# A change to a kernel

A Trainium2 kernel in Tile. Each change is traced through the code before it is run; then its result is given, and at the end why.

## The reference

~~~python
import numpy as np
def setup_inputs():
    n_experts, capacity, hidden, expert_hidden = 8, 256, 512, 2048
    return {
        "x": np.random.randn(n_experts, capacity, hidden).astype(np.float32),
        "w1": np.random.randn(n_experts, hidden, expert_hidden).astype(np.float32),
        "w2": np.random.randn(n_experts, expert_hidden, hidden).astype(np.float32),
        "b1": np.random.randn(n_experts, expert_hidden).astype(np.float32),
        "b2": np.random.randn(n_experts, hidden).astype(np.float32),
    }
def reference(x: np.ndarray, w1: np.ndarray, w2: np.ndarray,
              b1: np.ndarray, b2: np.ndarray) -> np.ndarray:
    h = np.matmul(x, w1) + b1[:, np.newaxis, :]
    h = np.maximum(h, 0)
    return (np.matmul(h, w2) + b2[:, np.newaxis, :]).astype(np.float32)
import numpy as _np_drawn
_drawn = setup_inputs
def setup_inputs():
    _np_drawn.random.seed(5911908)
    return _drawn()
~~~

## The kernel

This version passes the check below.

~~~python
from contextlib import ExitStack
import concourse.bass as bass
import concourse.tile as tile
from concourse import bass_utils, mybir
from concourse._compat import with_exitstack
@with_exitstack
def kernel_body(
    ctx: ExitStack,
    tc: tile.TileContext,
    x: bass.AP,
    w1: bass.AP,
    w2: bass.AP,
    b1: bass.AP,
    b2: bass.AP,
    out: bass.AP,
):
    nc = tc.nc
    fp32 = mybir.dt.float32
    fp16 = mybir.dt.float16
    relu = mybir.ActivationFunctionType.Relu
    PE = mybir.EngineType.PE
    E, T, H = x.shape
    M = w1.shape[2]
    P = 128
    nTB = T // P
    nKC = H // P
    nJ = M // P
    half = nJ // 2
    FIRST = 12
    B = 32
    nB = P // B
    LAG = 3
    NW = 3
    NPH = 4
    GROUPS = {0: 4, 4: 2}
    HALVED = (E - 2, E - 1)
    X_LOADS = {2: 2, 4: 4}
    group_of = {first + i: (first, n) for first, n in GROUPS.items() for i in range(n)}
    def sbuf(name, shape, dtype):
        return ctx.enter_context(nc.sbuf_tensor(name, shape, dtype))
    def sem(name):
        return ctx.enter_context(nc.semaphore(name=name))
    ones1 = sbuf("ones1", [1, P], fp16)
    warm = sbuf("warm", [1, P], fp16)
    b2_sb = sbuf("b2_sb", [1, (LAG + E) * H], fp16)
    b1_rows = sbuf("b1_rows", [E * nB, M // nB], fp32)
    b1T = sbuf("b1T", [P, nJ * B + nB - 1], fp32)
    w1_sb = sbuf("w1_sb", [P, NW * nKC * M], fp16)
    w2_sb = sbuf("w2_sb", [P, NW * nJ * H], fp16)
    xT = sbuf("xT", [P, 2 * nKC * T], fp16)
    hT = sbuf("hT", [P, (LAG + 1) * nJ * T], fp16)
    x32 = [sbuf(f"x32_{e}", [P, nTB, H], fp32) for e in range(2)]
    x16 = {}
    for e in range(2):
        x16[e] = (sbuf(f"x_{e}", [P, nTB, H], fp16), 0, nTB)
    x_group = {}
    for first, n in X_LOADS.items():
        R = n * T // P
        x_group[first] = sbuf(f"x_{first}", [P, R, H], fp16)
        for i in range(n):
            x16[first + i] = (x_group[first], i * (P // n), R)
    results = {}
    for first, n in GROUPS.items():
        t = sbuf(f"out_{first}", [P, n * nTB, H], fp32)
        for i in range(n):
            results[first + i] = t
    results[E - 2], results[E - 1] = x32
    ph = ctx.enter_context(nc.psum_tensor("ph", [P, NPH, H], fp32))
    po = ctx.enter_context(nc.psum_tensor("po", [P, 2 * nTB * H], fp32))
    landed = {}
    def load(engine, key, **kw):
        landed[key] = sem(f"d_{key}")
        engine.dma_start(**kw).then_inc(landed[key], 16)
    s_b1 = sem("b1T")
    s_xT = sem("xT")
    s_ph = sem("ph")
    s_credit = sem("ph_free")
    s_po = sem("po")
    s_out = [sem(f"out{tb}") for tb in range(nTB)]
    s_go = sem("weights")
    s_last = sem("last_stores")
    nc.vector.sem_inc(s_last, 16 * len(HALVED))
    def transposes(e):
        t, p0, R = x16[e]
        n = R // nTB
        if e >= 2:
            first = max(f for f in X_LOADS if f <= e)
            nc.vector.wait_ge(landed[f"x{first}"], 16)
            nc.vector.wait_ge(s_ph, nJ * (e - 1))
        mine = xT[:, e % 2 * nKC * T : (e % 2 + 1) * nKC * T].rearrange("p (kc t) -> p kc t", kc=nKC)
        last = None
        for g in range(T // R // B):
            src = t[p0 + B * g : p0 + B * (g + 1)]
            for b in range(nB):
                block = src[:, :, b * (H // nB) : (b + 1) * (H // nB)].rearrange(
                    "p (n tb) (i kc) -> p tb kc n i", tb=nTB, kc=nKC)
                dst = mine[b * B : (b + 1) * B].rearrange(
                    "p kc (tb g i n) -> p tb g kc n i", tb=nTB, i=B, n=n)
                if n == 1:
                    last = nc.vector.transpose(out=dst[:, :, g, :, 0, :], in_=block[:, :, :, 0, :])
                    continue
                for tb in range(nTB):
                    last = nc.vector.transpose(out=dst[:, tb, g], in_=block[:, tb])
        return last
    nc.vector.memset(ones1[:], 1.0)
    tc.keep_in_program_order(nc.scalar.activation(out=warm[:], in_=ones1[:], func=relu))
    tc.keep_in_program_order(nc.scalar.dma_start(
        out=b1_rows[:], in_=b1.rearrange("e (b i) -> (e b) i", b=nB)))
    for e in range(2):
        nc.sync.dma_start(out=x32[e][:], in_=x[e].rearrange("(p tb) h -> p tb h", tb=nTB))
    nc.vector.tensor_copy(out=x16[0][0][:], in_=x32[0][:])
    transposes(0)
    tc.keep_in_program_order(nc.scalar.copy(out=x16[1][0][:], in_=x32[1][:]))
    section = ctx.enter_context(ExitStack())
    by_hand = section.enter_context(tc.tile_critical(
        sync_engine=mybir.EngineType.SP, no_gpsimd_drain=True))
    def load_x(first):
        n = X_LOADS[first]
        R = n * T // P
        load(nc.gpsimd, f"x{first}", out=x_group[first][:],
             in_=x[first : first + n].rearrange("e (p r) h -> (e p) r h", r=R))
    def load_w1(e):
        if e >= NW:
            nc.gpsimd.wait_ge(s_ph, nJ * (e - NW + 1))
        at = e % NW * nKC * M
        load(nc.gpsimd, f"w1_{e}",
             out=w1_sb[:, at : at + nKC * M].rearrange("p (kc m) -> p kc m", kc=nKC),
             in_=w1[e].rearrange("(p kc) m -> p kc m", kc=nKC))
    def load_w2(e):
        if e >= NW:
            nc.gpsimd.wait_ge(s_po, nTB * (e - NW + 1))
        dst = w2_sb[:, e % NW * nJ * H : (e % NW + 1) * nJ * H].rearrange("p (j h) -> p j h", j=nJ)
        src = w2[e].rearrange("(p j) h -> p j h", j=nJ)
        cuts = (0, FIRST, nJ) if e in HALVED else (0, nJ)
        for lo, hi in zip(cuts, cuts[1:]):
            load(nc.gpsimd, f"w2_{e}_{lo}", out=dst[:, lo:hi], in_=src[:, lo:hi])
    def flush(first):
        n = GROUPS[first]
        for tb in range(nTB):
            nc.gpsimd.wait_ge(s_out[tb], first + n)
        load(nc.gpsimd, f"out{first}", in_=results[first][:],
             out=out[first : first + n].rearrange("e (p r) h -> (e p) r h", r=n * nTB))
    load_w1(0)
    load(nc.gpsimd, "b2", out=b2_sb[:, LAG * H :],
         in_=b2.rearrange("e h -> (e h)").rearrange("(o f) -> o f", o=1))
    for s in range(1, E + LAG - 1):
        if s < E:
            if s in X_LOADS:
                load_x(s)
            load_w1(s)
        if s >= LAG:
            load_w2(s - LAG)
    load_w2(E - 1)
    tc.wait_critical_data_deps()
    for first in GROUPS:
        flush(first)
    nc.vector.sem_inc(s_last, -16 * len(HALVED))
    nc.vector.sem_inc(s_xT, 1)
    for b in range(nB):
        turned = nc.vector.transpose(
            out=b1T[b * B : (b + 1) * B, nB - 1 - b : nB - 1 - b + nJ * B],
            in_=b1_rows[:].rearrange("r (i j) -> r j i", j=nJ),
        )
    turned.then_inc(s_b1, 1)
    def evict(e, tb):
        engine = nc.vector if tb else nc.scalar
        copy = nc.vector.tensor_copy if tb else nc.scalar.copy
        first, n = group_of.get(e, (e, 1))
        rows = P // n
        at = (e - first) * rows
        engine.wait_ge(s_po, nTB * e + tb + 1)
        for k in range(n):
            bank = (e % 2 * nTB + tb) * H
            last = copy(out=results[e][at : at + rows, k * nTB + tb, :],
                        in_=po[k * rows : (k + 1) * rows, bank : bank + H])
        last.then_inc(s_out[tb], 1)
    for s in range(E + LAG):
        if s + 1 < E:
            transposes(s + 1).then_inc(s_xT, 1)
        if s >= LAG:
            evict(s - LAG, 1)
    nc.scalar.wait_ge(s_b1, 1)
    for s in range(E + LAG):
        if s < E:
            split = group_of.get(s, (s, 1))[1]
            if s > LAG:
                nc.scalar.wait_ge(s_po, nTB * (s - LAG))
            for j in range(nJ):
                mine = hT[:, s % (LAG + 1) * nJ * T : (s % (LAG + 1) + 1) * nJ * T]
                bias_at = j * B + s * nB + nB - 1
                nc.scalar.wait_ge(s_ph, nJ * s + j + 1)
                nc.scalar.activation(
                    out=mine.rearrange("p (tb j k i) -> p j tb k i", tb=nTB, j=nJ, k=split)[:, j],
                    in_=ph[:, j % NPH, 0:T].rearrange("p (tb i k) -> p tb k i", tb=nTB, k=split),
                    func=relu,
                    bias=b1T[:, bias_at : bias_at + 1],
                    scale=1.0,
                ).then_inc(s_credit, 1)
        if s >= LAG:
            evict(s - LAG, 0)
    for first in GROUPS:
        nc.scalar.wait_ge(landed[f"out{first}"], 16)
    def go(key, n=1):
        nc.sync.wait_ge(landed[key], 16)
        nc.sync.sem_inc(s_go, n)
    def store(e, p0, p1, engine):
        dst = out[e].rearrange("(p r) h -> p r h", r=nTB)
        engine.dma_start(out=dst[p0:p1], in_=results[e][p0:p1]).then_inc(s_last, 16)
    for s in range(E + LAG):
        if s == 0:
            nc.sync.wait_ge(landed["b2"], 16)
        if s < E:
            nc.sync.wait_ge(s_xT, s + 1)
            go(f"w1_{s}")
        e = s - LAG
        if e >= 2:
            for tb in range(nTB):
                nc.sync.wait_ge(s_out[tb], e - 1)
        if e >= 0 and e not in HALVED:
            go(f"w2_{e}_0", 2 * nTB)
        elif e == E - 2:
            go(f"w2_{e}_0")
            go(f"w2_{e}_{FIRST}", 2 * nTB - 1)
        elif e == E - 1:
            go(f"w2_{e}_0")
            for tb in range(nTB):
                nc.sync.wait_ge(s_out[tb], e)
            store(E - 2, 0, P, nc.sync)
            go(f"w2_{e}_{FIRST}", 2 * nTB - 1)
    for tb in range(nTB):
        nc.sync.wait_ge(s_out[tb], E)
    store(E - 1, 0, P, nc.sync)
    nc.tensor.sem_inc(s_credit, NPH)
    def take(s, n=1):
        nc.tensor.wait_ge(s, n).then_inc(s, -n)
    def at(value, most):
        return nc.tensor.snap(value.with_bounds(min_val=0, max_val=most))
    with nc.Fori(0, E + LAG, 1, engines=[PE]) as s:
        nc.tensor.wait_ge(s_credit, NPH)
        w_at = at(s % NW * (nKC * M), (NW - 1) * nKC * M)
        with nc.tensor.If(s < E):
            x_at = at(s % 2 * (nKC * T), nKC * T)
            take(s_go)
            with nc.Fori(w_at, w_at + nJ, half, engines=[PE]) as w_from:
                w_from = w_from.with_bounds(min_val=0, max_val=(NW - 1) * nKC * M + half)
                for j in range(half):
                    for kc in range(nKC):
                        last = nc.tensor.matmul(
                            ph[:, j % NPH, 0:T],
                            w1_sb[:, bass.ds(w_from + (kc * M + j), P, nJ)],
                            xT[:, bass.ds(x_at + kc * T, T)],
                            start=(kc == 0),
                            stop=(kc == nKC - 1),
                        )
                        if kc == 0:
                            last.wait_op(s_credit, j + 1, "sem-ge")
                    last.then_inc(s_ph, 1)
                nc.tensor.sem_inc(s_credit, -half)
        with nc.tensor.If(s >= LAG):
            t_at = at((s + 1) % (LAG + 1) * (nTB * H), LAG * nTB * H)
            with nc.Fori(t_at, t_at + nTB * H, H, engines=[PE]) as t:
                t = t.with_bounds(min_val=0, max_val=((LAG + 1) * nTB - 1) * H)
                nc.tensor.wait_ge(s_go, 1)
                bank = po[:, bass.ds((t % (2 * nTB * H)).with_bounds(min_val=0, max_val=(2 * nTB - 1) * H), H)]
                nc.tensor.matmul(bank, ones1[:], b2_sb[:, bass.ds(s * H, H)],
                                 start=True, stop=False)
                for j in range(nJ):
                    if j == FIRST:
                        nc.tensor.wait_ge(s_go, 2)
                    last = nc.tensor.matmul(
                        bank,
                        hT[:, bass.ds(t * (nJ * P // H) + j * P, P)],
                        w2_sb[:, bass.ds(w_at + j * H, H)],
                        start=False,
                        stop=(j == nJ - 1),
                    )
                last.then_inc(s_po, 1)
                nc.tensor.sem_inc(s_go, -2)
    section.close()
    landing = nc.sync.nop().wait_op(s_last, 16 * len(HALVED), "sem-ge")
    tc.add_manual_dep(landing.ins, by_hand.name, mybir.DependencyInfo(
        mybir.DependencyClass.NoSync, mybir.DependencyReason.DATA), reason="behind the section")
_INS = ['x', 'w1', 'w2', 'b1', 'b2']
_OUTS = [((8, 256, 512), 'float32')]
def kernel(**inputs):
    import numpy as _np
    import concourse.bacc as _bacc
    import concourse.tile as _tile
    from concourse import mybir as _mybir
    from concourse.bass_utils import run_bass_kernel_spmd as _run
    nc = _bacc.Bacc("TRN2", target_bir_lowering=False, num_devices=1)
    arrays, args = {}, []
    for name in _INS:
        a = _np.ascontiguousarray(inputs[name])
        if a.dtype.kind in "iu":
            a = a.astype(_np.int64)
        arrays[f"in_{name}_dram"] = a
        args.append(nc.dram_tensor(f"in_{name}_dram", a.shape, _mybir.dt.from_np(a.dtype), kind="ExternalInput").ap())
    for i, (shape, dtype) in enumerate(_OUTS):
        dt = _mybir.dt.from_np(_np.dtype(dtype))
        args.append(nc.dram_tensor(f"out_{i}_dram", shape, dt, kind="ExternalOutput").ap())
    with _tile.TileContext(nc) as tc:
        kernel_body(tc, *args)
    r = _run(nc, [arrays], core_ids=[0])
    got = tuple(r.results[0][f"out_{i}_dram"] for i in range(len(_OUTS)))
    return got[0]
~~~

## The check

Each version is built for the chip and then run in the instruction-level simulator with its race detector on. The run must end, and the outputs must be finite and agree with the reference within bounds. A version can fail by a data race, a semaphore race, a deadlock, NaN or inf, wrong values, a read of memory that it has not written, or a refusal by the build. The simulator fills memory that was never written with NaN and refuses most reads of bytes that still belong to an earlier tile. Tile gives a tile its slot at its first write; tiles of one tag take their slots in the order in which the code first writes them, while other ready work may be reordered; a deadlock over slots is found when the kernel is built.

## Change 1, to the kernel above

~~~diff
--- before.py
+++ after.py
@@ -163,8 +163,9 @@
         )
     turned.then_inc(s_b1, 1)
     def evict(e, tb):
-        engine = nc.vector if tb else nc.scalar
-        copy = nc.vector.tensor_copy if tb else nc.scalar.copy
+        by_vector = tb == (0 if e == E - 1 else 1)
+        engine = nc.vector if by_vector else nc.scalar
+        copy = nc.vector.tensor_copy if by_vector else nc.scalar.copy
         first, n = group_of.get(e, (e, 1))
         rows = P // n
         at = (e - first) * rows
@@ -178,7 +179,7 @@
         if s + 1 < E:
             transposes(s + 1).then_inc(s_xT, 1)
         if s >= LAG:
-            evict(s - LAG, 1)
+            evict(s - LAG, 0 if s - LAG == E - 1 else 1)
     nc.scalar.wait_ge(s_b1, 1)
     for s in range(E + LAG):
         if s < E:
@@ -197,7 +198,7 @@
                     scale=1.0,
                 ).then_inc(s_credit, 1)
         if s >= LAG:
-            evict(s - LAG, 0)
+            evict(s - LAG, 1 if s - LAG == E - 1 else 0)
     for first in GROUPS:
         nc.scalar.wait_ge(landed[f"out{first}"], 16)
     def go(key, n=1):
~~~

### Trace

1. The diff, in order.
 - Hunk 1, `evict`: `by_vector = tb == (0 if e == E - 1 else 1)` selects engine and copy. It touches `po` banks, `results[e]`, `s_po` waits and `s_out[tb]` increments.
 - Hunk 2, vector loop: the last trip calls `evict(7, 0)` in place of `evict(7, 1)`.
 - Hunk 3, scalar loop: the last trip calls `evict(7, 1)` in place of `evict(7, 0)`.

2. Do caller and selected engine agree? With e=0, the vector loop passes tb=1, and 1==1 gives vector; the scalar loop passes 0, and 0==1 gives scalar. The middle trip e=4 is the same. With e=7 the vector loop passes 0, and 0==0 gives vector; the scalar loop passes 1, and 1==0 gives scalar. All sixteen (e, tb) pairs are emitted once, each within the loop of its own engine.

3. Addresses for e=7. `group_of.get(7, (7, 1))` gives n=1, rows=128, at=0. Vector reads bank offset (1*2+0)*512=1024 and writes `x32[1][:, 0, :]`; scalar reads 1536 and writes `x32[1][:, 1, :]`. PE at s=10: `t_at` = 11%4*1024 = 3072, and 3072%2048 = 1024; next t=3584 gives 1536. Each reader therefore reads the bank that PE fills for that tb. Both operands are fp32, PSUM to SBUF, 512 elements, which ScalarE and VectorE may both do.

4. Is each bank complete when read? `engine.wait_ge(s_po, nTB * e + tb + 1)` gives 15 for vector and 16 for scalar. PE increments `s_po` once per t, on the last matmul, so 15 means tb 0 of expert 7 is done and 16 means tb 1. While vector reads the third bank of `po`, PE writes the fourth. The Trainium skill's PSUM page makes a collision a matter of the same bank and quadrant; these differ, and scalar's read starts only after PE's last write.

5. Bank reuse: expert 7 overwrites the banks of expert 5. Before the `go` for e=7, sync waits `s_out[tb] >= 6`. Those six increments of `s_out[0]` are scalar's for e=0..5 and those of `s_out[1]` vector's for the same experts. The owner swap starts only at e=7, so this wait keeps its meaning provided no e=7 increment can arrive early.

6. That is the main question: `s_out[0]` now has seven increments by scalar and one by vector. Could vector's one stand in for scalar's seventh at `wait_ge(s_out[tb], e)` with e=7, letting `store(E - 2, ...)` read an unfinished half? Vector needs `s_po` at 15. PE reaches 15 only past `if j == FIRST: nc.tensor.wait_ge(s_go, 2)` in expert 7. Sync gives 1 by `go(f"w2_{e}_0")`, and the rest by the `go` behind both waits for 7. Hence s_out[0] >= 7 was met by scalar's e=0..6 alone, before vector can add the eighth.

7. Mirror case: scalar adds to `s_out[1]` for e=7 after `s_po` 16, later still. The value 7 was reached by vector's e=0..6 beforehand. The eight increments of each semaphore are thus ordered across the two engines.

8. Other waiters: gpsimd's `flush` waits for 4 and 6. Even if it looks late and sees 8, the increments for e=0..5 precede the eighth by the chain of step 6, so `out_0` and `out_4` are complete. The final sync wait for 8 needs seven from one engine plus one from the other on each semaphore, so `store(E - 1, ...)` follows both copies.

9. Overwriting `x32[1]`: its earlier reader is `nc.scalar.copy(out=x16[1][0][:], ...)`. Scalar writing half 1 comes after much of its own queue and after PE work which consumed the result. Vector writing half 0 comes after `transposes(1)` read `x16[1]`, which needs that copy. Each half stays behind the read.

10. Can anything hang? Vector's last trip waits for 15, scalar's for 16. PE needs for these only `s_go`, which needs `s_out` at 7: scalar's `evict(6, 0)` (s_po 13) and vector's `evict(6, 1)` (s_po 14), both one trip earlier in their own queues. Neither waits for an e=7 copy. Scalar's subsequent waits on `out0` and `out4` depend on `s_out` 4 and 6, so no cycle forms.

11. Weighing: the riskiest new access is vector's increment of `s_out[0]` for expert 7, beside sync's wait for 7. It closes by `go(f"w2_{e}_{FIRST}", 2 * nTB - 1)` standing behind that wait, with PE's `wait_ge(s_go, 2)`. Some doubt remains over how strictly the detector treats two incrementing engines; the passing code already has scalar and PE both changing `s_credit`. The forecast is a pass.

Verdict before the run: it passes the check (chance of passing: 88 in 100).

### Result

The version passed the check. It also gave the right result on a Trainium2 chip.

## Why change 1 passed

A near version failed with a data race:

~~~text
PsumBankConflict: PSUM bank conflict (core 0): Activation READ(po) and the earlier DVE READ(po) both use PSUM bank 7, partitions 0-31, and nothing orders them: the earlier instruction is DVE instruction #124 and engine Activation is only synchronized with DVE instructions through #123.
Prior Instruction I-246 : DVE TensorCopy wait:S[po]>=16 out=[dt.float32@x32_1_set+512:[[1024, 128], [1, 256]]] in=[dt.float32@po_set+1536:[[2048, 128], [1, 256]]]  update:S[out1]++1
Current Instruction I-539 : ACT TensorCopy wait:S[po]>=16 out=[dt.float32@x32_1_set+768:[[1024, 128], [1, 256]]] in=[dt.float32@po_set+1792:[[2048, 128], [1, 256]]]  update:S[out1]++1
~~~

From that version to this one:

~~~diff
--- before.py
+++ after.py
@@ -163,5 +163,8 @@
         )
     turned.then_inc(s_b1, 1)
-    def evict(e, tb, engine, copy, lo=0, hi=H):
+    def evict(e, tb):
+        by_vector = tb == (0 if e == E - 1 else 1)
+        engine = nc.vector if by_vector else nc.scalar
+        copy = nc.vector.tensor_copy if by_vector else nc.scalar.copy
         first, n = group_of.get(e, (e, 1))
         rows = P // n
@@ -170,6 +173,6 @@
         for k in range(n):
             bank = (e % 2 * nTB + tb) * H
-            last = copy(out=results[e][at : at + rows, k * nTB + tb, lo:hi],
-                        in_=po[k * rows : (k + 1) * rows, bank + lo : bank + hi])
+            last = copy(out=results[e][at : at + rows, k * nTB + tb, :],
+                        in_=po[k * rows : (k + 1) * rows, bank : bank + H])
         last.then_inc(s_out[tb], 1)
     for s in range(E + LAG):
@@ -177,5 +180,5 @@
             transposes(s + 1).then_inc(s_xT, 1)
         if s >= LAG:
-            evict(s - LAG, 1, nc.vector, nc.vector.tensor_copy, hi=H // 2 if s - LAG == E - 1 else H)
+            evict(s - LAG, 0 if s - LAG == E - 1 else 1)
     nc.scalar.wait_ge(s_b1, 1)
     for s in range(E + LAG):
@@ -196,6 +199,5 @@
                 ).then_inc(s_credit, 1)
         if s >= LAG:
-            evict(s - LAG, 0, nc.scalar, nc.scalar.copy)
-    evict(E - 1, 1, nc.scalar, nc.scalar.copy, lo=H // 2)
+            evict(s - LAG, 1 if s - LAG == E - 1 else 0)
     for first in GROUPS:
         nc.scalar.wait_ge(landed[f"out{first}"], 16)
@@ -228,5 +230,5 @@
             go(f"w2_{e}_{FIRST}", 2 * nTB - 1)
     for tb in range(nTB):
-        nc.sync.wait_ge(s_out[tb], E + tb)
+        nc.sync.wait_ge(s_out[tb], E)
     store(E - 1, 0, P, nc.sync)
     nc.tensor.sem_inc(s_credit, NPH)
~~~

The riskiest places are the `po` banks and the shared `s_out` counts. In the last trip vector reads `po` at 1024 to 1536 after `s_po` 15, and scalar reads 1536 to 2048 after 16. `bank = (e % 2 * nTB + tb) * H` with the full slice `bank : bank + H` gives each bank exactly one reader, so the two copies need no mutual order.

The near version split tb 1 of the last expert between the engines. Its vector copy took `hi=H // 2` and its scalar copy `lo=H // 2`: in the message, `po_set+1536` and `po_set+1792`, 256 columns each, both behind `S[po]>=16`. The columns are disjoint but both lie in PSUM bank 7, and nothing orders the two reads. The rule is in the message and in the Trainium skill's PSUM page: two engines on one bank and quadrant collide, reads against reads included.

The count holds as well. `nc.sync.wait_ge(s_out[tb], e)` at e=7 precedes `go(f"w2_{e}_{FIRST}", 2 * nTB - 1)`, and PE's `nc.tensor.wait_ge(s_go, 2)` needs that `go`; so no copy of expert 7 can supply a seventh increment.

The trace in hindsight. The forecast was right. Steps 3 and 4 decided the bank question, steps 6 and 7 the semaphore. In step 9, "Vector writing half 0 comes after `transposes(1)` read `x16[1]`" is true, and vector's own wait for `s_po` 15 also puts it behind. Step 10's "only `s_go`" leaves out `nc.tensor.wait_ge(s_credit, NPH)` at the head of PE's trip; scalar's activations of expert 7 had met that wait by the trip s=8, so no cycle comes of it. Recounted: 11%4*1024 = 3072, 3072%2048 = 1024, then 3584%2048 = 1536; waits 15 and 16; seven increments before the eighth. No other step is inexact. The doubt in step 11 about two engines incrementing one semaphore is settled for the simulator by the pass; the chip run gave the right result.

To carry over. When eviction work moves between ScalarE and VectorE, check that each PSUM bank and quadrant still has one reader or ordered readers, disjoint columns being no protection, and that for every intermediate wait on a now shared semaphore the increments it counts precede any that it does not count.
